# A change to a kernel

A Trainium2 kernel in Tile. Each change is traced through the code before it is run; then its result is given, and at the end why.

## The inputs

From the reference program:

~~~python
D_MODEL = 1024
BATCH = 1
SEQ = 1024
DEPTH = 1
CHUNK = 64
LEFT_CHUNKS = 8
BAND = (LEFT_CHUNKS + 1) * CHUNK
ATT_HEADS = 8
ATT_HEAD_DIM = 64
ATT_WIDTH = ATT_HEADS * ATT_HEAD_DIM
MAX_REL_DIST = 128
SGU_CHUNK = 128
SGU_GROUPS = 4
SGU_WIDTH = 512
SGU_GROUP_DIM = SGU_WIDTH // SGU_GROUPS
N_BRANCHES = 2
IN_WIDTH = 3 * ATT_WIDTH + 2 * SGU_WIDTH + N_BRANCHES * D_MODEL
D_FF = -(-(8 * D_MODEL) // (3 * 256)) * 256
EPS = 1e-6
kernel_name = "hybrid_chunk_attn_sgu_block"
_first_inputs = setup_inputs
_narrow_inputs = setup_inputs
~~~

The reference program's inputs, by name, type and shape:

~~~text
x: float32 [1, 1024, 1024]
norm_mix: float32 [1, 1024]
w_in: float32 [1, 1024, 4608]
att_rel_bias: float32 [1, 8, 257]
sgu_norm_gain: float32 [1, 512]
sgu_norm_bias: float32 [1, 512]
sgu_w: float32 [1, 4, 128, 128]
sgu_b: float32 [1, 4, 128]
w_br_att: float32 [1, 512, 1024]
w_br_sgu: float32 [1, 512, 1024]
b_gate: float32 [1, 2, 1024]
w_out: float32 [1, 1024, 1024]
norm_ffn: float32 [1, 1024]
w_ffn_in: float32 [1, 1024, 5632]
w_ffn_out: float32 [1, 2816, 1024]
norm_final: float32 [1024]
~~~

## The kernel

This version passes the check below. Parts that the changes do not touch are left out, as marked.

~~~python
from contextlib import ExitStack
import numpy as np
import concourse.bass as bass
import concourse.tile as tile
from concourse import mybir
from concourse._compat import with_exitstack
from concourse.masks import make_identity
F32 = mybir.dt.float32
F32R = mybir.dt.float32r
AF = mybir.ActivationFunctionType
OP = mybir.AluOpType
P = 128
D = 1024
S = 1024
KB = D // P
HALF = 512
NT = S // P
HEADS = 8
DH = 64
PAIRS = HEADS // 2
BANDT = 5
GROUPS = 4
DFF = 2816
FB = DFF // P
PARTS = 3
LAST = FB - 6 * PARTS
EPS = 1e-6
NEG = -1e30
GELU_A = 0.044715
GELU_C = 0.7978845608028654
@with_exitstack
def encoder_block(ctx: ExitStack, tc: tile.TileContext, xT, w_in, w_v, w_vs, w_att, w_sgu, w_out,
                  w_ffn_in, w_ffn_out, rel, sgu_wT, sgu_rows, sgu_b, vecs, out):
    nc = tc.nc
    PSUM = bass.MemoryType.PSUM
    const = ctx.enter_context(tc.tile_pool(name="const", bufs=1))
    slots = ctx.enter_context(tc.tile_pool(name="slots", bufs=36))
    wpool = ctx.enter_context(tc.tile_pool(name="wpool", bufs=2))
    tmps = ctx.enter_context(tc.tile_pool(name="tmps", bufs=5))
    small = ctx.enter_context(tc.tile_pool(name="small", bufs=4))
    dram = ctx.enter_context(tc.tile_pool(name="dram", bufs=1, space=bass.MemoryType.DRAM))
    mixer = ctx.enter_context(ExitStack())
    more = mixer.enter_context(tc.tile_pool(name="more", bufs=3))
    ps_d = ctx.enter_context(tc.tile_pool(name="ps_d", bufs=3, space=PSUM))
    banks = ctx.enter_context(ExitStack())
    ps_w = banks.enter_context(tc.tile_pool(name="ps_w", bufs=1, space=PSUM))
    ctx.enter_context(tc.manual_schedule())
    def slot(name, shape=(P, S), dt=F32, pool=slots):
        return pool.tile(list(shape), dt, name=name, tag="slot")
    def tmp(name, shape=(P, HALF), dt=F32):
        return tmps.tile(list(shape), dt, name=name, tag="tmp")
    psum = {"wide": ps_w, "dense": [ps_d], "n": 0}
    def dense_ps(name):
        pools = psum["dense"]
        psum["n"] += 1
        return pools[psum["n"] % len(pools)].tile([P, HALF], F32, name=name, tag="dense")
    def wide_ps(name, tag, shape=(P, S)):
        if psum["wide"] is None:
            return dense_ps(name)
        return psum["wide"].tile(list(shape), F32, name=name, tag=tag)
    units = []
    def block(name, src, cols, keep=None):
        units.append(dict(name=name, src=src, cols=cols, keep=keep))
        return units[-1]
    state = {"dma": 0, "split": 0}
    def two_slots(name, pool=slots):
        return [slot(f"{name}_{part}", dt=F32R, pool=pool) for part in ("hi", "lo")]
    def hi_lo_slot(name):
        t = slot(name, (P, 2, HALF), F32R)
        return t[:, 0], t[:, 1]
    def weight_parts(name, pool=wpool):
        return [pool.tile([P, D], F32R, name=f"{name}_{part}", tag=part) for part in ("hi", "lo")]
    def dma_to(n):
        while state["dma"] < min(n, len(units)):
            u = units[state["dma"]]
            u["raw"] = wpool.tile([P, u["cols"]], F32, name=u["name"] + "_raw", tag="raw")
            nc.sync.dma_start(u["raw"], u["src"])
            state["dma"] += 1
    def split_to(n):
        while state["split"] < min(n, len(units)):
            u = units[state["split"]]
            dma_to(state["split"] + 1)
            u["hi"], u["lo"] = (u["keep"] or weight_parts)(u["name"])
            u["hi"], u["lo"] = u["hi"][:, :u["cols"]], u["lo"][:, :u["cols"]]
            nc.scalar.copy(u["hi"], u["raw"])
            nc.gpsimd.tensor_tensor(out=u["lo"], in0=u["raw"], in1=u["hi"].bitcast(F32), op=OP.subtract)
            state["split"] += 1
    def begin(u):
        n = units.index(u)
        split_to(n + 1)
        dma_to(n + 3)
        split_to(n + 2)
    def split(dst, src, lo_engine=None):
        hi, lo = dst
        nc.scalar.copy(hi, src)
        (lo_engine or nc.gpsimd).tensor_tensor(out=lo, in0=src, in1=hi.bitcast(F32), op=OP.subtract)
    def passes(u, k, rhs):
        hi, lo = rhs
        wh, wl = u["hi"][:, k * P:(k + 1) * P], u["lo"][:, k * P:(k + 1) * P]
        return ((wh, hi), (wh, lo), (wl, hi))
    def half_unit(u, rhs, s, ps):
        kc = len(rhs)
        for k in range(kc):
            for i, (w, x) in enumerate(passes(u, k, rhs[k])):
                nc.tensor.matmul(ps, w, x[:, s], start=k == 0 and i == 0, stop=k == kc - 1 and i == 2)
                yield
    pending = []
    def late_ops(keep, n=None):
        while len(pending) > keep and n != 0:
            if next(pending[0], 0) == 0:
                pending.pop(0)
            elif n is not None:
                n -= 1
    def dense(u, rhs, evac):
        begin(u)
        for half in range(2):
            ps = dense_ps(f"{u['name']}_{half}")
            s = slice(half * HALF, (half + 1) * HALF)
            late_ops(1)
            yield from half_unit(u, rhs, s, ps)
            ops = evac(half, s, ps)
            if ops is not None:
                pending.append(ops)
    def drain(*gens):
        for g in gens:
            for _ in g:
                pass
    qw, kw, uw = {}, {}, {}
    for j in range(PAIRS):
        qw[j] = block(f"wq{j}", w_in[j], D)
        kw[j] = block(f"wk{j}", w_in[4 + j], D)
        if j == 0:
            vw = [block(f"wv{i}", w_v[i], D, keep=two_slots) for i in range(4)]
    for g in range(GROUPS):
        uw[g] = block(f"wu{g}", w_in[8 + g], D)
    gw = {}
    bw = {}
    for b, wb in enumerate((w_att, w_sgu)):
        for j in range(KB):
            gw[b, j] = block(f"wg{b}_{j}", w_in[12 + 8 * b + j], D)
            bw[b, j] = block(f"wb{b}_{j}", wb[j], HALF)
            if b == 0 and j == 1:
                vsw = [block(f"wvs{i}", w_vs[i], D, keep=lambda n, i=i: two_slots(n, late if i < 3 else more)) for i in range(4)]
    ow = [[block(f"wo{half}_{j}", w_out[j], D) for j in range(KB)] for half in range(2)]
    vec = const.tile([P, 40], F32, name="vec")
    nc.scalar.dma_start(vec, vecs)
    g_mix, g_ffn, g_fin, b_gate = vec[:, 0:8], vec[:, 8:16], vec[:, 16:24], vec[:, 24:40]
    ident = const.tile([P, P], F32, name="ident")
    make_identity(nc, ident)
    ones = const.tile([P, 1], F32, name="ones")
    nc.gpsimd.memset(ones, 1.0)
    minus_half = const.tile([P, NT], F32, name="minus_half")
    nc.gpsimd.memset(minus_half, -0.5)
    def inverse_rms(name, ss, n):
        a = small.tile([P, n], F32, name=name + "_a", tag="rms_a")
        y = small.tile([P, n], F32, name=name + "_y", tag="rms_y")
        t = small.tile([P, n], F32, name=name + "_t", tag="rms_t")
        nc.vector.tensor_scalar(a, ss, 1.0 / D, EPS, op0=OP.mult, op1=OP.add)
        return newton(y, a, t)
    def newton(y, a, t):
        nc.gpsimd.tensor_tensor(out=y, in0=a, in1=minus_half[:, :a.shape[1]], op=OP.pow)
        nc.vector.scalar_tensor_tensor(t, y, -0.5, y, op0=OP.mult, op1=OP.mult)
        nc.vector.tensor_tensor(out=t, in0=t, in1=a, op=OP.mult)
        nc.vector.scalar_tensor_tensor(y, t, 1.5, y, op0=OP.add, op1=OP.mult)
        return y
    def sum_features(name, acc, n, tag="v"):
        ps = wide_ps(name, tag, (P, HALF if tag == "v" else S))
        for i in range(n):
            nc.tensor.matmul(ps[:, i:i + 1], acc[:, i * P:(i + 1) * P], ones, start=True, stop=True)
        return ps[:, :n]
    def spread(cols, ps, n):
        for i in range(n):
            nc.tensor.transpose(ps[:, i * P:(i + 1) * P], cols[:, i:i + 1].to_broadcast([P, P]), ident)
    xg = []
    acc = slot("acc")
    def load_x(k):
        xk = slot(f"x{k}")
        nc.sync.dma_start(xk, xT[k * P:(k + 1) * P, :])
        hi, lo = slot(f"xh{k}", dt=F32R), slot(f"xl{k}", dt=F32R)
        xg.append((hi, lo))
        nc.scalar.activation(hi, xk, AF.Copy, scale=g_mix[:, k:k + 1])
        return xk
    def square_x(k, xk):
        hi, lo = xg[k]
        nc.vector.scalar_tensor_tensor(lo, xk, g_mix[:, k:k + 1], hi.bitcast(F32), op0=OP.mult, op1=OP.subtract)
        q = acc if k == 0 else slot(f"xq{k}")
        nc.scalar.activation(q, xk, AF.Square)
        if k:
            nc.vector.tensor_tensor(out=acc, in0=acc, in1=q, op=OP.add)
    def load_first(u, c0, c1):
        s = slice(c0, c1)
        if c0 == 0:
            for part in ("raw", "hi", "lo"):
                u[part] = wpool.tile([P, D], F32 if part == "raw" else F32R, name=u["name"] + part, tag=part)
        nc.sync.dma_start(u["raw"][:, s], u["src"][:, s])
        nc.scalar.copy(u["hi"][:, s], u["raw"][:, s])
        nc.gpsimd.tensor_tensor(out=u["lo"][:, s], in0=u["raw"][:, s], in1=u["hi"][:, s].bitcast(F32), op=OP.subtract)
    warm = small.tile([P, 1], F32, name="warm", tag="warm", bufs=1)
    nc.scalar.activation(warm, ones, AF.Square)
# ... lines 200 to 208 left out
    for k in range(2, KB):
        square_x(k, load_x(k))
        if k >= 6:
            split_to(k - 3)
    dma_to(6)
    split_to(6)
    first = [dense_ps("q0a"), dense_ps("q0b"), dense_ps("k0a"), wide_ps("k0b", "v", (P, HALF))]
    for k in range(KB):
        for i, u in enumerate((qw[0], kw[0])):
            for n, (w, x) in enumerate(passes(u, k, xg[k])):
                for half in range(2):
                    nc.tensor.matmul(first[2 * i + half], w, x[:, half * HALF:(half + 1) * HALF],
                                     start=k == 0 and n == 0, stop=k == KB - 1 and n == 2)
    ss = sum_features("ss1", acc, NT, "t")
    def project(ps, pieces, t):
        for k in range(KB):
            u, i = pieces[k // 2], k % 2
            wh, wl = (u[part][:, i * HALF:(i + 1) * HALF] for part in ("hi", "lo"))
            hi, lo = (x[:, t * P:(t + 1) * P] for x in xg[k])
            for n, (a, b) in enumerate(((hi, wh), (hi, wl), (lo, wh))):
                nc.tensor.matmul(ps, a, b, start=k == 0 and n == 0, stop=k == KB - 1 and n == 2)
                yield
    dma_to(6)
    split_to(6)
    v = [(slot(f"vh{i}", (P, 2, HALF), F32R), slot(f"vl{i}", (P, 2, HALF), F32R)) for i in range(NT // 2)]
    rstd = slot("rstd")
    rstd_tok = const.tile([P, NT], F32, name="rstd_tok")
    def head_operands(j):
        return {n: slot(f"{n}{j}", dt=F32R) for n in ("qa", "qb", "ka", "kb", "kl")}
    def q_evac(o):
        def evac(half, s, ps):
            t = tmp("qt")
            nc.vector.scalar_tensor_tensor(t, ps, DH ** -0.5, rstd[:, s], op0=OP.mult, op1=OP.mult)
            yield 1
            nc.scalar.copy(o["qa"][:DH, s], t[:DH])
            yield 1
            nc.scalar.copy(o["qb"][DH:, s], t[DH:])
            yield 1
            nc.gpsimd.tensor_tensor(out=o["qa"][DH:, s], in0=t[:DH], in1=o["qa"][:DH, s].bitcast(F32), op=OP.subtract)
            nc.gpsimd.tensor_tensor(out=o["qb"][:DH, s], in0=t[DH:], in1=o["qb"][DH:, s].bitcast(F32), op=OP.subtract)
        return evac
    def k_evac(o):
        def evac(half, s, ps):
            t = tmp("kt")
            nc.vector.tensor_tensor(out=t, in0=ps, in1=rstd[:, s], op=OP.mult)
            yield 1
            nc.scalar.copy(o["ka"][:DH, s], t[:DH])
            yield 1
            nc.scalar.copy(o["kb"][DH:, s], t[DH:])
            yield 1
            nc.vector.tensor_copy(o["ka"][DH:, s], o["ka"][:DH, s].bitcast(F32))
            yield 1
            nc.vector.tensor_copy(o["kb"][:DH, s], o["kb"][DH:, s].bitcast(F32))
            yield 1
            for n, r in (("ka", slice(0, DH)), ("kb", slice(DH, P))):
                nc.gpsimd.tensor_tensor(out=o["kl"][r, s], in0=t[r], in1=o[n][r, s].bitcast(F32), op=OP.subtract)
        return evac
    nc.vector.tensor_copy(rstd_tok, inverse_rms("rms1", ss, NT))
    qk = {0: head_operands(0)}
    for i in range(NT // 2):
        ps = wide_ps(f"v{i}", "st"[i % 2], (P, 2, HALF))
        for n in range(2):
            drain(project(ps[:, n], vw, 2 * i + n))
            if i == 0 and n == 0:
                ps2 = wide_ps("rstd1", "t")
                spread(rstd_tok, ps2, NT)
                nc.scalar.copy(rstd, ps2)
        if i:
            dma_to(6 + i)
            split_to(5 + i)
        if i == 0:
            for evac, tiles in ((q_evac(qk[0]), first[:2]), (k_evac(qk[0]), first[2:])):
                for half in range(2):
                    drain(evac(half, slice(half * HALF, (half + 1) * HALF), tiles[half]))
        for n in range(2):
            t = 2 * i + n
            hi, lo = (x[:, n] for x in v[i])
            nc.scalar.activation(hi, ps[:, n], AF.Copy, scale=rstd_tok[:, t:t + 1])
            nc.vector.scalar_tensor_tensor(lo, ps[:, n], rstd_tok[:, t:t + 1], hi.bitcast(F32),
                                           op0=OP.mult, op1=OP.subtract)
    att = [slot(f"att{j}", pool=more if j else slots) for j in range(PAIRS)]
    biases = {}
    band = BANDT * P
    def load_bias(h):
        b = apool.tile([P, band], F32, name=f"bias{h}", tag="bias", bufs=4)
        nc.sync.dma_start(b[:, 3 * P:], rel[h])
        nc.gpsimd.tensor_copy(b[:, :3 * P], b[:, 3 * P:3 * P + 1].to_broadcast([P, 3 * P]))
        nc.gpsimd.memset(b[DH:, :64], NEG)
        nc.gpsimd.memset(b[:DH, band - 64:], NEG)
        biases[h] = b
    steps = [(2 * j + n, (t + 4 * n) % NT) for j in range(PAIRS) for t in range(NT) for n in range(2)]
    live = {}
    def scores(i):
        h, t = steps[i]
        nb = min(t + 1, BANDT)
        w = nb * P
        k0 = (t + 1) * P - w
        o = qk[h // 2]
        q, k, r = ((o["qa"], o["ka"], slice(0, DH)), (o["qb"], o["kb"], slice(DH, P)))[h % 2]
        parts = 2 if nb == BANDT else 1
        c = w // parts
        ps = wide_ps(f"s{i}", "s", (P, 2, HALF))
        qs = slice(t * P, (t + 1) * P)
        for a in range(parts):
            ks = slice(k0 + a * c, k0 + (a + 1) * c)
            nc.tensor.matmul(ps[:, a, :c], q[:, qs], k[:, ks], start=True, stop=False)
            nc.tensor.matmul(ps[:, a, :c], q[r, qs], o["kl"][r, ks], start=False, stop=True)
        p = apool.tile([P, band], F32, name=f"p{i}", tag="p")
        low, tot, inv = (small.tile([P, 1], F32, name=f"{n}{i}", tag=n) for n in ("low", "tot", "inv"))
        bias = biases[h][:, band - w:]
        nc.vector.tensor_tensor_reduce(
            out=p[:, :w].rearrange("p (a c) -> p a c", a=parts), in0=ps[:, :parts, :c],
            in1=bias.rearrange("p (a c) -> p a c", a=parts), scale=-1.0, scalar=3e38,
            op0=OP.add, op1=OP.min, accum_out=low)
        live[i] = dict(p=p[:, :w], low=low, tot=tot, inv=inv, nb=nb)
    def exponents(i):
        e = live[i]
        nc.scalar.activation(e["p"], e["p"], AF.Exp, bias=e["low"], scale=-1.0, accum_out=e["tot"])
        nc.vector.reciprocal(e["inv"], e["tot"])
        nc.vector.tensor_scalar(e["p"], e["p"], e["inv"], None, op0=OP.mult)
    def turn(i):
        e = live[i]
        ps = wide_ps(f"t{i}", "t")
        for b in range(e["nb"]):
            nc.tensor.transpose(ps[:, b * P:(b + 1) * P], e["p"][:, b * P:(b + 1) * P], ident)
        w = e["nb"] * P
        hi, lo = (apool.tile([P, band], F32R, name=f"pt{n}{i}", tag=f"pt{n}") for n in "hl")
        nc.scalar.copy(hi[:, :w], ps[:, :w])
        nc.vector.tensor_tensor(out=lo[:, :w], in0=ps[:, :w], in1=hi[:, :w].bitcast(F32), op=OP.subtract)
        e["pt"] = (hi, lo)
    def values(i):
        h, t = steps[i]
        e = live.pop(i)
        hi, lo = e["pt"]
        ps = wide_ps(f"o{i}", "v", (P, HALF))[:DH, :P]
        nb = e["nb"]
        for b in range(nb):
            kt = t - nb + 1 + b
            vh, vl = (x[:, kt % 2, h * DH:(h + 1) * DH] for x in v[kt // 2])
            bs = slice(b * P, (b + 1) * P)
            for n, (x, y) in enumerate(((vh, hi), (vh, lo), (vl, hi))):
                nc.tensor.matmul(ps, x, y[:, bs], start=b == 0 and n == 0, stop=b == nb - 1 and n == 2)
        r = slice((h % 2) * DH, (h % 2) * DH + DH)
        nc.vector.tensor_copy(att[h // 2][r, t * P:(t + 1) * P], ps)
    def project_pair(j):
        qk[j] = head_operands(j)
        yield from dense(qw[j], xg, q_evac(qk[j]))
        yield from dense(kw[j], xg, k_evac(qk[j]))
    def gelu_ops(x):
        a = tmp("gelu")
        def cubic():
            nc.scalar.activation(a, x, AF.Square)
            yield 1
            nc.vector.tensor_scalar(a, a, GELU_A, 1.0, op0=OP.mult, op1=OP.add)
            yield 1
            nc.gpsimd.tensor_tensor(out=a, in0=a, in1=x, op=OP.mult)
            yield 1
        def rest(dst):
            nc.scalar.activation(a, a, AF.Tanh, scale=GELU_C)
            yield 1
            nc.vector.scalar_tensor_tensor(dst, a, 1.0, x, op0=OP.add, op1=OP.mult)
            yield 1
        return cubic, rest
    gu = []
    def project_u(g):
        gu.append(slot(f"gu{g}"))
        def evac(half, s, ps):
            x = tmp("ux")
            nc.vector.tensor_tensor(out=x, in0=ps, in1=rstd[:, s], op=OP.mult)
            yield 1
            cubic, rest = gelu_ops(x)
            yield from cubic()
            yield from rest(gu[g][:, s])
        yield from dense(uw[g], xg, evac)
    def take(gen, n):
        for _ in range(n):
            if next(gen, 0) == 0:
                return
    with tc.tile_pool(name="apool", bufs=2) as apool:
        load_bias(0)
        load_bias(1)
        filler = iter(())
        for i in range(len(steps) + 2):
            if i % (2 * NT) == 0 and i < len(steps):
                drain(filler)
                late_ops(0)
                j = i // (2 * NT) + 1
                filler = project_pair(j) if j < PAIRS else (x for g in range(GROUPS) for x in project_u(g))
            share = 8 if i < 2 or i >= len(steps) else 3 if j < PAIRS else 5
            if i < len(steps):
                if i % NT == 4 and j < PAIRS:
                    load_bias(2 * j + i // NT % 2)
                scores(i)
            take(filler, share)
            late_ops(0, 1)
            if 1 <= i <= len(steps):
                turn(i - 1)
            if i < len(steps):
                exponents(i)
            take(filler, share)
            late_ops(0, 1 if j < PAIRS else 2)
            if i >= 2:
                values(i - 2)
        drain(filler)
        late_ops(0)
    late = mixer.enter_context(tc.tile_pool(name="late", bufs=6))
    vh = []
    rows = slot("rows", (P, 2, HALF))
    nc.sync.dma_start(rows, sgu_rows.partition_broadcast(P))
    mix = slot("mix", (P, 2, GROUPS, P), pool=more)
    nc.sync.dma_start(mix[:, 0], sgu_wT)
    nc.sync.dma_start(mix[:, 1], sgu_b.partition_broadcast(P))
    for g in range(GROUPS):
        nc.gpsimd.affine_select(out=mix[:, 0, g], in_=mix[:, 0, g], pattern=[[1, P]], compare_op=OP.is_ge,
                                fill=0.0, base=0, channel_multiplier=-1)
    def gate_values():
        split_to(units.index(vsw[-1]) + 1)
        vh.extend(slot(f"vs{i}", (P, 2, HALF)) for i in range(NT // 2))
        agg = small.tile([P, NT, 2], F32, name="agg", tag="agg", bufs=1)
        scale = small.tile([P, NT], F32, name="lnr", tag="lnr", bufs=1)
        rest = {}
        def gelu_end(t):
            y = vh[t // 2][:, t % 2]
            drain(rest.pop(t)(y))
            stats = small.tile([P, 6], F32, name=f"stats{t}", tag="stats")
            nc.vector.bn_stats(stats, y)
            nc.vector.bn_aggr(agg[:, t], stats)
        def deviations(t0, n):
            a, s = (small.tile([P, n], F32, name=f"ln{x}{t0}", tag=f"ln{x}") for x in "as")
            r = scale[:, t0:t0 + n]
            nc.vector.tensor_scalar(a, agg[:, t0:t0 + n, 1], 0.25, EPS, op0=OP.mult, op1=OP.add)
            newton(r, a, s)
            nc.vector.tensor_scalar(r, r, 0.5, None, op0=OP.mult)
        def normalize(t):
            y = vh[t // 2][:, t % 2]
            nc.vector.scalar_tensor_tensor(y, y, agg[:, t, 0:1], rows[:, 0], op0=OP.subtract, op1=OP.mult)
            nc.vector.scalar_tensor_tensor(y, y, scale[:, t:t + 1], rows[:, 1], op0=OP.mult, op1=OP.add)
        for t in range(NT):
            ps = dense_ps(f"vs{t}")
            drain(project(ps, vsw, t))
            x = tmp("vsx")
            nc.scalar.activation(x, ps, AF.Copy, scale=rstd_tok[:, t:t + 1])
            cubic, rest[t] = gelu_ops(x)
            drain(cubic())
            if t:
                gelu_end(t - 1)
            if t == 4:
                deviations(0, 4)
            if t > 4:
                normalize(t - 5)
                after = units.index(vsw[-1]) + 1
                dma_to(after + t - 4)
                split_to(after + t - 5)
        normalize(3)
        yield 1
        gelu_end(NT - 1)
        yield 1
        deviations(4, 4)
        yield 1
        for t in range(4, NT):
            normalize(t)
            yield 1
    sgu = []
    def mix_positions(g):
        pair = two_slots(f"sgu{g}", late if g < 3 else more)
        sgu.append(pair)
        mp = wide_ps(f"mix{g}", "st"[g % 2], (P, NT, P))
        for t in range(NT):
            nc.tensor.matmul(mp[:, t], vh[t // 2][:, t % 2, g * P:(g + 1) * P], mix[:, 0, g], start=True, stop=True)
        for half in range(2):
            s = slice(half * HALF, (half + 1) * HALF)
            m = tmp("mixed")
            nc.vector.tensor_tensor(out=m.rearrange("p (n t) -> p n t", n=4), in0=mp[:, 4 * half:4 * half + 4],
                                    in1=mix[:, 1, g][:, None, :].to_broadcast([P, 4, P]), op=OP.add)
            nc.vector.scalar_tensor_tensor(m, m, 0.5, gu[g][:, s], op0=OP.mult, op1=OP.mult)
            split([d[:, s] for d in pair], m)
    attT = []
    for j in range(PAIRS):
        attT.append(two_slots(f"attT{j}"))
        split(attT[j], att[j], nc.vector)
    m0, merged = [], ([], [])
    def gate_evac(b, j, gate):
        def evac(half, s, ps):
            gate[half] = tmp("gate")
            nc.vector.tensor_tensor(out=gate[half], in0=ps, in1=rstd[:, s], op=OP.mult)
            nc.scalar.activation(gate[half], gate[half], AF.Sigmoid, bias=b_gate[:, 8 * b + j:8 * b + j + 1])
        return evac
    def branch_evac(b, j, gate):
        def evac(half, s, ps):
            if b:
                merged[half].append(hi_lo_slot(f"merged{half}_{j}"))
            elif half == 0:
                m0.append(slot(f"m0_{j}"))
            if b == 0:
                nc.vector.tensor_tensor(out=m0[j][:, s], in0=ps, in1=gate[half], op=OP.mult)
                return
            last = j == KB - 1
            if last and half:
                split_to(units.index(ow[0][1]) + 1)
            m = tmp("merged")
            nc.vector.tensor_tensor(out=m, in0=ps, in1=gate[half], op=OP.mult)
            (nc.vector if last else nc.gpsimd).tensor_tensor(out=m, in0=m, in1=m0[j][:, s], op=OP.add)
            split(merged[half][j], m, nc.vector)
        return evac
    ending = iter(())
    for b, rhs in enumerate((attT, sgu)):
        for j in range(KB):
            gate = {}
            for n, _ in enumerate(dense(gw[b, j], xg, gate_evac(b, j, gate))):
                if n % 6 == 5:
                    next(ending, 0)
            drain(dense(bw[b, j], rhs, branch_evac(b, j, gate)))
            if b == 0 and j == 1:
                ending = gate_values()
                next(ending)
            if b == 0 and 2 <= j < 2 + GROUPS:
                mix_positions(j - 2)
    mixer.close()
    banks.close()
    ps_f = ctx.enter_context(tc.tile_pool(name="ps_f", bufs=5, space=PSUM))
    psum.update(wide=None, dense=[ps_d] * 3 + [ps_f] * 5, n=-1)
    ffn = ctx.enter_context(ExitStack())
    fpool = ffn.enter_context(tc.tile_pool(name="fpool", bufs=2))
    def ftmp(name):
        return fpool.tile([P, HALF], F32, name=name, tag="ftmp", bufs=6)
    h = []
    h_dram = dram.tile([KB, P, S], F32, name="h_dram")
    act_dram = dram.tile([FB, P, S], F32, name="act_dram")
    halves = (slice(0, HALF), slice(HALF, S))
    def add_squares(acc, x, first, engine):
        if first:
            nc.scalar.activation(acc, x, AF.Square)
            return
        q = tmp("sq")[:, :x.shape[1]]
        nc.scalar.activation(q, x, AF.Square)
        engine.tensor_tensor(out=acc, in0=acc, in1=q, op=OP.add)
    def residual(j):
        if j < KB:
            h.append(slot(f"h{j}"))
            nc.sync.dma_start(h[j], xT[j * P:(j + 1) * P, :])
    def operand(name):
        return [[slot(f"{name}{part}{i}", (P, 2, HALF), F32R) for i in range(2)] for part in "hl"]
    def put(name, k, src, lo_engine):
        split([x[k // 2][:, k % 2] for x in right[name]], src, lo_engine)
    right = {}
    exact = [slot(f"exact{i}", (P, 2, HALF)) for i in range(KB // 2)]
    def normed(k, s, bc, dst):
        nc.vector.scalar_tensor_tensor(dst, h[k][:, s], g_ffn[:, k:k + 1], bc, op0=OP.mult, op1=OP.mult)
    AHEAD = 4
    order = [("1", 0)] + [x for f in range(1, AHEAD) for x in (("1", f), ("2", f - 1))] + [("2", AHEAD - 1)]
    for f in range(FB):
        order += [("5", f)] * (f == 0 or f >= AHEAD) + [("6", f), ("3", f), ("7", f)]
        if f + 1 < AHEAD:
            order += [("5", f + 1), ("4", f)]
# ... lines 563 to 566 left out
    moving = {"1": "b11", "2": "b21", "3": "b22", "4": "t4", "5": "t1", "6": "t2", "7": "t3"}
    raws, sums, parts, state_f = {}, {}, {}, {"next": 0}
    def load_raw(f, i):
        name = f"f{'gu'[i]}{f}"
        pool = (fpool, wpool)[i if f < 2 else 1 - f % 2]
        t = slot(name) if 2 <= f < AHEAD else pool.tile([P, D], F32, name=name, tag="raw")
        nc.sync.dma_start(t, w_ffn_in[i * FB + f])
        raws.setdefault(f, []).append(t)
    def load_pair(f):
        if f < FB:
            load_raw(f, 0)
            load_raw(f, 1)
    def combine(name, op, x, y):
        t = fpool.tile([P, HALF], F32, name=name, tag="sum", bufs=3)
        nc.vector.tensor_tensor(out=t, in0=x, in1=y, op=op)
        return t
    def prepare_to(n):
        while state_f["next"] < min(n, len(order)):
            i = state_f["next"]
            p, f = order[i]
            if i % 2 == 0:
# ... lines 588 to 597 left out
            else:
                src = {"1": g0, "2": g1, "4": u1}[p]
            c = slice(i % 2 * HALF, (i % 2 + 1) * HALF)
            split([x[:, c] for x in parts[i // 2]], src)
            if (p, f) == ("7", 1):
                load_pair(5)
            if p == "4" and (f == 1 or f > 3):
                load_pair(4 if f == 1 else f + 2)
            state_f["next"] += 1
    acc = [ftmp("acc0"), ftmp("acc1")]
    residual(0)
    stream = [(half, j) for half in range(2) for j in range(KB)]
    begin(ow[0][0])
    for n, (half, j) in enumerate(stream):
        s = halves[half]
        if half == 0:
            residual(j + 1)
        ps = dense_ps(f"wo{half}_{j}")
        drain(half_unit(ow[half][j], merged[half], halves[0], ps))
        if n + 1 < len(stream):
            begin(ow[stream[n + 1][0]][stream[n + 1][1]])
        if n == KB + 3:
# ... lines 620 to 637 left out
        if half == 1:
            nc.sync.dma_start(h_dram[j], h[j])
            for k in ((), (0,), (1, 2), (3, 4), (5, 6), (7,), (), ())[j]:
# ... lines 641 to 643 left out
                blk = exact[k // 2][:, k % 2]
                normed(k, halves[0], bc, blk)
                put(name, k % 4, blk, nc.vector)
    live = {}
    def product(i):
# ... lines 649 to 655 left out
        for k in range(4):
            hi, lo = (x[k // 2][:, k % 2] for x in right[moving[p]])
            ws = slice(k * P, (k + 1) * P)
            for n, (w, x) in enumerate(((wh, hi), (wh, lo), (wl, hi))):
                nc.tensor.matmul(e[name], w[:, ws], x, start=first and k == 0 and n == 0,
                                 stop=k == 3 and n == 2, skip_group_check=True)
        if i % 2:
            del parts[i // 2]
    def store_act(f, half, x):
        nc.sync.dma_start(act_dram[f][:, halves[half]], x)
    def collect(i):
        p, f = order[i]
        e = live[f]
        if p == "1":
            if f < 2:
                e["sg"] = [ftmp(f"p1_{f}"), ftmp(f"g0_{f}")]
            else:
                t = slot(f"sg{f}", (P, 2, HALF))
                e["sg"] = [t[:, 0], t[:, 1]]
            nc.scalar.copy(e["sg"][0], e["c1"])
        elif p == "2":
            nc.scalar.activation(e["sg"][1], e["c1"], AF.Silu)
        elif p == "5":
            e["p15"] = ftmp(f"p15_{f}")
            nc.scalar.copy(e["p15"], e["c3"])
            nc.gpsimd.tensor_tensor(out=e["p15"], in0=e["p15"], in1=e["sg"][0], op=OP.add)
        elif p == "6":
            e["g"] = tmp(f"g{f}")
# ... lines 684 to 687 left out
        elif p == "7":
            u = tmp(f"u1_{f}")
            nc.vector.tensor_tensor(out=u, in0=e["c2"], in1=e["p15"], op=OP.add)
            nc.vector.tensor_tensor(out=u, in0=u, in1=e["g"], op=OP.mult)
            store_act(f, 1, u)
        else:
            u = tmp(f"u0_{f}")
            nc.vector.tensor_tensor(out=u, in0=e["c2"], in1=e["sg"][0], op=OP.add)
            nc.vector.tensor_tensor(out=u, in0=u, in1=e["sg"][1], op=OP.mult)
            store_act(f, 0, u)
            del live[f]
    b12, t12, b22 = [], [], []
    def at(tiles, k):
        return tiles[k // 2][:, k % 2]
    def fill(tiles, name):
        tiles.extend(slot(f"{name}{i}", (P, 2, HALF)) for i in range(2))
    def put_low(low):
        engine, lo, src, hi = low.pop(0)
        engine.tensor_tensor(out=lo, in0=src, in1=hi, op=OP.subtract)
    def other_operands(bc):
        low = []
        def put_later(name, k, src):
            hi, lo = (x[k // 2][:, k % 2] for x in right[name])
            nc.scalar.copy(hi, src)
            low.append((nc.vector if k % 2 else nc.gpsimd, lo, src, hi.bitcast(F32)))
            if len(low) > 1:
                put_low(low)
        fill(b12, "b12")
        fill(t12, "t12")
        right["t1"] = operand("t1")
        for k in range(4):
            normed(k, halves[1], bc, at(b12, k))
            nc.vector.tensor_tensor(out=at(t12, k), in0=at(b12, k), in1=at(exact, k), op=OP.subtract)
            put_later("t1", k, at(t12, k))
            yield 1
        fill(b22, "b22f")
        right["t2"] = operand("t2")
        for k in range(4):
            normed(4 + k, halves[1], bc, at(b22, k))
            nc.vector.tensor_tensor(out=at(t12, k), in0=at(b22, k), in1=at(t12, k), op=OP.subtract)
            put_later("t2", k, at(t12, k))
# ... lines 729 to 733 left out
        for name, tiles, x, y in (("t3", b12, b22, b12), ("t4", exact[2:], exact[2:], t12)):
# ... lines 735 to 740 left out
    others = iter(())
    last_pair = order.index(("4", FB - 2))
    for i in range(last_pair - 5):
        prepare_to(i + 4)
# ... lines 745 to 750 left out
        if i == 1:
            bc = dense_ps("bc2_1")
            spread(cols, bc, 4)
            others = other_operands(bc)
        take(others, (0, 2, 1, 2, 1, 2, 2, 2, 2, 3, 2, 2)[i] if i < 12 else 2)
    order_g = [(0, 0, "1")] + [x for r in range(1, 4) for x in ((0, r, "1"), (0, r - 1, "2"))] + [(0, 3, "2")]
    order_g += [(c, r, p) for c in range(PARTS) for r in range(4) for p in ("1652734" if c else "65734")]
    fo = [block(f"fo{j}", w_ffn_out[j][:, PARTS * 6 * P:], LAST * P, keep=hi_lo_slot) for j in range(KB)]
    staged, right_g, act = {}, {}, {}
    W3 = 3 * P
    def stage_act(f):
        staged[f] = slot(f"stage{f}")
        nc.sync.dma_start(staged[f], act_dram[f])
    def operands_g(c):
        low = []
        one, two = ([staged.pop(6 * c + 3 * i + k) for k in range(3)] for i in range(2))
        x = {n: [t[:, halves[h]] for t in ts] for n, ts, h in
             (("b11", one, 0), ("b12", one, 1), ("b21", two, 0), ("b22", two, 1))}
        x.update(t1=x["b11"], t2=x["b11"], t3=x["b12"], t4=x["b21"])
        sums = dict(t1=("b12", "b11"), t2=("b22", "t1"), t3=("b22", "b12"), t4=("b21", "t2"))
        n = 0
        for name in ("b11", "t1", "t2", "b21", "t3", "b22", "t4") if c else ("b11", "b21", "t1", "t2", "t3", "b22", "t4"):
            right_g[c, name] = []
            for k in range(3):
# ... lines 775 to 778 left out
                hi, lo = hi_lo_slot(f"{name}_{c}_{k}")
                right_g[c, name].append((hi, lo))
                nc.scalar.copy(hi, src)
                low.append((nc.vector if n % 3 == 2 else nc.gpsimd, lo, src, hi.bitcast(F32)))
                n += 1
                if len(low) > 1:
                    put_low(low)
                yield 1
        put_low(low)
    rows_g, parts_g, sums_g, state_g = {}, {}, {}, {"next": 0}
    def load_rows(n):
        c, r = n // 4, n % 4
        if c < PARTS:
            rows_g[c, r] = []
            for j in (2 * r, 2 * r + 1):
                t = slot(f"fo{c}_{j}") if r % 2 or n == 2 else wpool.tile([P, D], F32, name=f"fo{c}_{j}", tag="raw")
                nc.sync.dma_start(t[:, :2 * W3], w_ffn_out[j][:, c * 2 * W3:(c + 1) * 2 * W3])
                rows_g[c, r].append(t)
    def prepare_g(n):
        while state_g["next"] < min(n, len(order_g)):
            i = state_g["next"]
            c, r, p = order_g[i]
            s_g = sums_g.setdefault(r, {})
            (a11, a12), (a21, a22) = ((t[:, :W3], t[:, W3:2 * W3]) for t in rows_g[c, r])
            def combine(name, op, x, y):
                t = tmp(f"{name}_{i}")[:, :W3]
                nc.vector.tensor_tensor(out=t, in0=x, in1=y, op=op)
                return t
# ... lines 807 to 813 left out
            else:
                src = {"1": a11, "2": a12, "4": a22, "5": s_g.get("s1")}[p]
            t = wpool.tile([P, D], F32R, name=f"g{i}", tag=("hi", "lo")[i % 2])
            parts_g[i] = t[:, :W3], t[:, HALF:HALF + W3]
            split(parts_g[i], src)
            if p == "4":
                load_rows(4 * c + r + 2 if c else {0: 4, 3: 5}.get(r, 4 * PARTS))
            state_g["next"] += 1
    moving_g = {"1": "b11", "2": "b21", "3": "b22", "4": "t4", "5": "t1", "6": "t2", "7": "t3"}
    banks_g = {}
    def product_g(i):
        c, r, p = order_g[i]
        name, first = {"1": ("c1", True), "2": ("c1", False), "5": ("c3", True), "3": ("c3", False),
                       "6": ("c2", True), "7": ("c2", False), "4": ("c2", False)}[p]
        if first:
            banks_g[name, r] = dense_ps(f"{name}_{c}_{r}")
        wh, wl = parts_g.pop(i)
        for k, (hi, lo) in enumerate(right_g[c, moving_g[p]]):
            ws = slice(k * P, (k + 1) * P)
            for n, (w, x) in enumerate(((wh, hi), (wh, lo), (wl, hi))):
                nc.tensor.matmul(banks_g[name, r], w[:, ws], x, start=first and k == 0 and n == 0,
                                 stop=k == 2 and n == 2, skip_group_check=True)
# ... lines 836 to 840 left out
        name, row, half = {"1": ("c1", None, None), "2": ("c1", 0, 0), "5": ("c3", 1, 1), "3": ("c3", 0, 1),
                           "6": ("c2", 0, 1), "7": ("c2", 1, 1), "4": ("c2", 1, 0)}[p]
# ... lines 843 to 848 left out
    def split_act(f):
        act[f] = two_slots(f"act{f}")
        split(act[f], staged.pop(f), nc.vector)
# ... lines 852 to 864 left out
        take(coming, 2 if order[i] in (("5", FB - 1), ("6", FB - 1), ("3", FB - 1)) else 1)
# ... lines 866 to 873 left out
    gpool = ctx.enter_context(tc.tile_pool(name="gpool", bufs=1))
    h_all = gpool.tile([P, KB, S], F32, name="h_all", tag="h")
    h = [h_all[:, j] for j in range(KB)]
    first_g = gpool.tile([P, 4, HALF], F32, name="first_g", tag="first")
# ... lines 878 to 893 left out
        take(coming, 2 if i in (1, 3, 5, 6, 7, 8, 9, 10, 18, 22) else 1)
# ... lines 895 to 905 left out
        ps = wide_ps(f"ss3_{i}", "v")
# ... lines 907 to 912 left out
        ps = dense_ps(f"bc3_{i}")[:, :b - a]
        spread(cols, ps, n)
        rstd = tmp(f"rstd3_{i}")[:, :b - a]
# ... lines 916 to 945 left out
def _blocks(w):
    k, n = w.shape[0] // P, w.shape[1] // P
    return np.ascontiguousarray(w.reshape(k, P, n, P).transpose(2, 1, 0, 3).reshape(n, P, k * P))
def _pieces(w):
    return np.ascontiguousarray(w.reshape(4, 2, P, HALF).transpose(0, 2, 1, 3).reshape(4, P, 2 * HALF))
def kernel(**inputs):
# ... lines 952 to 954 left out
    w_in = a["w_in"][0]
# ... lines 956 to 975 left out
    aps = {n[3:]: nc.dram_tensor(n, v.shape, mybir.dt.from_np(v.dtype), kind="ExternalInput").ap()
           for n, v in arrays.items()}
    out = nc.dram_tensor("out", (D, S), F32, kind="ExternalOutput").ap()
# ... lines 979 to 983 left out
~~~

## The check

Each version is built for the chip and then run in the instruction-level simulator with its race detector on. The run must end, and the outputs must be finite and agree with the reference within bounds. A version can fail by a data race, a semaphore race, a deadlock, NaN or inf, wrong values, a read of memory that it has not written, or a refusal by the build. The simulator fills memory that was never written with NaN and refuses most reads of bytes that still belong to an earlier tile. Tile gives a tile its slot at its first write; tiles of one tag take their slots in the order in which the code first writes them, while other ready work may be reordered; a deadlock over slots is found when the kernel is built.

## Change 1, to the kernel above

~~~diff
--- before.py
+++ after.py
@@ -1,4 +1,5 @@
 from contextlib import ExitStack
+from itertools import chain
 import numpy as np
 import concourse.bass as bass
 import concourse.tile as tile
@@ -24,6 +25,7 @@
 FB = DFF // P
 PARTS = 3
 LAST = FB - 6 * PARTS
+SHARES = (((5, 4), (5, 4)), ((5, 4), (5, 4)), ((3, 3), (3, 3)), ((5, 4), (5, 4)))
 EPS = 1e-6
 NEG = -1e30
 GELU_A = 0.044715
@@ -40,7 +42,7 @@
     small = ctx.enter_context(tc.tile_pool(name="small", bufs=4))
     dram = ctx.enter_context(tc.tile_pool(name="dram", bufs=1, space=bass.MemoryType.DRAM))
     mixer = ctx.enter_context(ExitStack())
-    more = mixer.enter_context(tc.tile_pool(name="more", bufs=3))
+    more = mixer.enter_context(tc.tile_pool(name="more", bufs=4))
     ps_d = ctx.enter_context(tc.tile_pool(name="ps_d", bufs=3, space=PSUM))
     banks = ctx.enter_context(ExitStack())
     ps_w = banks.enter_context(tc.tile_pool(name="ps_w", bufs=1, space=PSUM))
@@ -49,6 +51,7 @@
         return pool.tile(list(shape), dt, name=name, tag="slot")
     def tmp(name, shape=(P, HALF), dt=F32):
         return tmps.tile(list(shape), dt, name=name, tag="tmp")
+    halves = (slice(0, HALF), slice(HALF, S))
     psum = {"wide": ps_w, "dense": [ps_d], "n": 0}
     def dense_ps(name):
         pools = psum["dense"]
@@ -131,8 +134,8 @@
         kw[j] = block(f"wk{j}", w_in[4 + j], D)
         if j == 0:
             vw = [block(f"wv{i}", w_v[i], D, keep=two_slots) for i in range(4)]
-    for g in range(GROUPS):
-        uw[g] = block(f"wu{g}", w_in[8 + g], D)
+        for g in {1: (0,), 2: (1,), 3: (2, 3)}.get(j, ()):
+            uw[g] = block(f"wu{g}", w_in[8 + g], D)
     gw = {}
     bw = {}
     for b, wb in enumerate((w_att, w_sgu)):
@@ -286,7 +289,7 @@
             nc.scalar.activation(hi, ps[:, n], AF.Copy, scale=rstd_tok[:, t:t + 1])
             nc.vector.scalar_tensor_tensor(lo, ps[:, n], rstd_tok[:, t:t + 1], hi.bitcast(F32),
                                            op0=OP.mult, op1=OP.subtract)
-    att = [slot(f"att{j}", pool=more if j else slots) for j in range(PAIRS)]
+    att = []
     biases = {}
     band = BANDT * P
     def load_bias(h):
@@ -371,7 +374,7 @@
         return cubic, rest
     gu = []
     def project_u(g):
-        gu.append(slot(f"gu{g}"))
+        gu.append(slot(f"gu{g}", pool=more if g < 2 else slots))
         def evac(half, s, ps):
             x = tmp("ux")
             nc.vector.tensor_tensor(out=x, in0=ps, in1=rstd[:, s], op=OP.mult)
@@ -380,6 +383,11 @@
             yield from cubic()
             yield from rest(gu[g][:, s])
         yield from dense(uw[g], xg, evac)
+    early = []
+    def early_gate(half, s, ps):
+        if not early:
+            early.append(slot("early"))
+        nc.vector.tensor_tensor(out=early[0][:, s], in0=ps, in1=rstd[:, s], op=OP.mult)
     def take(gen, n):
         for _ in range(n):
             if next(gen, 0) == 0:
@@ -392,21 +400,23 @@
             if i % (2 * NT) == 0 and i < len(steps):
                 drain(filler)
                 late_ops(0)
-                j = i // (2 * NT) + 1
-                filler = project_pair(j) if j < PAIRS else (x for g in range(GROUPS) for x in project_u(g))
-            share = 8 if i < 2 or i >= len(steps) else 3 if j < PAIRS else 5
+                j = i // (2 * NT)
+                att.append(slot(f"att{j}", pool=more if j in (1, 2) else slots))
+                filler = chain(*((project_pair(1), project_u(0)), (project_pair(2), project_u(1)), (project_pair(3),),
+                                 (project_u(2), project_u(3), dense(gw[0, 0], xg, early_gate)))[j])
+            share = SHARES[j][i % 2]
             if i < len(steps):
-                if i % NT == 4 and j < PAIRS:
-                    load_bias(2 * j + i // NT % 2)
+                if i % NT == 4 and j + 1 < PAIRS:
+                    load_bias(2 * j + 2 + i // NT % 2)
                 scores(i)
-            take(filler, share)
+            take(filler, share[0])
             late_ops(0, 1)
             if 1 <= i <= len(steps):
                 turn(i - 1)
             if i < len(steps):
                 exponents(i)
-            take(filler, share)
-            late_ops(0, 1 if j < PAIRS else 2)
+            take(filler, share[1])
+            late_ops(0, 1 + (j == PAIRS - 1))
             if i >= 2:
                 values(i - 2)
         drain(filler)
@@ -415,13 +425,13 @@
     vh = []
     rows = slot("rows", (P, 2, HALF))
     nc.sync.dma_start(rows, sgu_rows.partition_broadcast(P))
-    mix = slot("mix", (P, 2, GROUPS, P), pool=more)
+    mix = slot("mix", (P, 2, GROUPS, P))
     nc.sync.dma_start(mix[:, 0], sgu_wT)
     nc.sync.dma_start(mix[:, 1], sgu_b.partition_broadcast(P))
-    for g in range(GROUPS):
-        nc.gpsimd.affine_select(out=mix[:, 0, g], in_=mix[:, 0, g], pattern=[[1, P]], compare_op=OP.is_ge,
-                                fill=0.0, base=0, channel_multiplier=-1)
     def gate_values():
+        for g in range(GROUPS):
+            nc.gpsimd.affine_select(out=mix[:, 0, g], in_=mix[:, 0, g], pattern=[[1, P]], compare_op=OP.is_ge,
+                                    fill=0.0, base=0, channel_multiplier=-1)
         split_to(units.index(vsw[-1]) + 1)
         vh.extend(slot(f"vs{i}", (P, 2, HALF)) for i in range(NT // 2))
         agg = small.tile([P, NT, 2], F32, name="agg", tag="agg", bufs=1)
@@ -514,15 +524,24 @@
     for b, rhs in enumerate((attT, sgu)):
         for j in range(KB):
             gate = {}
-            for n, _ in enumerate(dense(gw[b, j], xg, gate_evac(b, j, gate))):
-                if n % 6 == 5:
+            if b or j:
+                for n, _ in enumerate(dense(gw[b, j], xg, gate_evac(b, j, gate))):
+                    if (b, j) == (0, 1) and n % 12 == 11:
+                        split_to(units.index(vsw[n // 12]) + 1)
+                    if n % 9 == 8:
+                        next(ending, 0)
+            else:
+                for half, s in enumerate(halves):
+                    gate[half] = early[0][:, s]
+                    nc.scalar.activation(gate[half], gate[half], AF.Sigmoid, bias=b_gate[:, :1])
+            for n, _ in enumerate(dense(bw[b, j], rhs, branch_evac(b, j, gate))):
+                if n % 9 == 8:
                     next(ending, 0)
-            drain(dense(bw[b, j], rhs, branch_evac(b, j, gate)))
             if b == 0 and j == 1:
                 ending = gate_values()
                 next(ending)
-            if b == 0 and 2 <= j < 2 + GROUPS:
-                mix_positions(j - 2)
+            if b == 0 and 3 <= j < 3 + GROUPS:
+                mix_positions(j - 3)
     mixer.close()
     banks.close()
     ps_f = ctx.enter_context(tc.tile_pool(name="ps_f", bufs=5, space=PSUM))
@@ -534,7 +553,6 @@
     h = []
     h_dram = dram.tile([KB, P, S], F32, name="h_dram")
     act_dram = dram.tile([FB, P, S], F32, name="act_dram")
-    halves = (slice(0, HALF), slice(HALF, S))
     def add_squares(acc, x, first, engine):
         if first:
             nc.scalar.activation(acc, x, AF.Square)
~~~

### Trace

1. The hunks, in order.
 - The import of `chain` and the `SHARES` table affect pacing only.
 - `more` goes from 3 to 4 buffers of 4096 bytes.
 - `halves` is defined earlier.
 - The `wu` units move between the q/k units in `units`.
 - `att` becomes a list filled per period: att0 and att3 in `slots`, att1 and att2 in `more`.
 - gu0 and gu1 go to `more`; gu2 and gu3 stay in `slots`.
 - `early_gate` adds one slot, `early`.
 - The attention loop gets a new filler, new shares and a re-based `j`.
 - `mix` moves from `more` to `slots`, and its `affect_select` loop (spelled `affine_select` in the code) moves into `gate_values`.
 - The gate/branch loop uses `early` for (0,0), splits the vsw units inside gate (0,1), advances `ending` every 9th matmul, and calls `mix_positions(j - 3)` for j = 3..6 instead of `j - 2` for j = 2..5.
 - The old `halves` line goes away.

2. Does the space still fit? In the attention phase:
 - slots 36*4096 = 147456, wpool 6*4096 = 24576, tmps 5*2048 = 10240, more 16384.
 - apool 10*2560 = 25600. The sum is 224256.
 - const is about 768 and the visible small tags about 1280, which gives about 226304 of 229376 (224 KiB).

 The passing code later holds slots, wpool and tmps together with gpool's 32768 + 8192, so 223232 plus the same small pools. That already exceeds the 208 KiB that the Trainium skill's SBUF page calls usable, so the builder's limit is evidently higher. The new attention total is 1024 bytes above that one. No printed line closes this exactly, but a refusal looks unlikely. With `late` the sum is 147456+24576+10240+16384+24576 = 223232.

3. Unit order against consumption. The list is wq0, wk0, wv0-3, wq1, wk1, wu0, wq2, wk2, wu1, wq3, wk3, wu2, wu3, wg0_0, wb0_0, wg0_1, wb0_1, wvs0-3. The fillers use wq1 wk1 wu0 / wq2 wk2 wu1 / wq3 wk3 / wu2 wu3 wg0_0. The orders match, so the two wpool buffers per tag rotate as before. `dense(gw[0,0])` calls `split_to(n + 2)`, which reaches wb0_0, and `dma_to(n + 3)`, which reaches wg0_1. The keep lambda that names `late` is not called before `late` exists.

4. Does `chain(*(...)[j])` start the wrong work? All the members are generators, so building the unused ones runs nothing. Period 0 has 96 + 48 = 144 matmul yields against 16*9; period 2 has 96 against 16*6. `drain(filler)` and `late_ops(0)` at each boundary cover any remainder before `qk[j]` is read. `load_bias(2 * j + 2 + ...)` with the re-based j gives biases 2..7, as before.

5. Is `att[h // 2]` there when it is read? `values(i - 2)` touches pair j or j-1, and both are appended by then. In the tail, i = 64 and 65, j stays 3. That holds.

6. Slots during attention. The base is xg 16 + rstd 1 + v 8 = 25.
 - Period 0: + qk0 5 + qk1 5 + att0 = 36.
 - Periods 1 and 2: two sets of qk and att0, again 36.
 - Period 3: 25 + qk3 5 + att0 + att3 + gu2 + gu3 + early = 35.

 `more` holds gu0, att1, gu1 and att2: four of four. All fit.

7. PSUM and tmp in period 3. `early_gate` returns None after reading its bank at once, while `late_ops(1)` leaves at most one older evacuation pending. That is at most two unread dense banks of three. A GELU evacuation holds two tmps. `early[0][:, s]` is written for both halves before the Sigmoid reads it. The VectorE multiply takes one PSUM and one SBUF input, which is legal.

8. `more` after attention. The attT splits free att1 and att2, then vsw3 hi/lo take those two buffers beside gu0 and gu1. sgu3 comes after vsw3 is dead. `late` takes vsw0-2 (six), later sgu0-2. The `split_to(units.index(vsw[n // 12]) + 1)` calls run at n = 11, 23, 35 and 47, giving indices 0..3. These close.

9. Are `mix` and `ending` ordered? `affine_select` runs in the first `next(ending)`, after the DMA into `mix`, and Tile orders the pair. For (0,2) the nexts fall at n = 8, 17, 26, 35, 44 of the gate: gelu_end(7), deviations, normalize 4, 5, 6. The one at n = 8 of the branch is normalize(7). So `vh` is complete before `mix_positions(0)` at j = 3, and `rows` is dead before m0_2's first write, which follows the 12th branch matmul.

10. Slots in the b = 0 loop. Lasting: xg 16, rstd 1, attT 8 = 25. Besides these come gu2, gu3, mix, rows, early, vs and m0.
 - j=0: 25 + gu2, gu3, mix, rows = 29; early makes 30; m0_0 makes 31; early is then dead: 30.
 - j=1: m0_1 gives 31, then vs0-3 give 35.
 - j=2: rows is freed (34), m0_2 gives 35.
 - j=3: m0_3 gives 36. Then `mix_positions(0)` runs. It reads gu0, which lives in `more`, so no slot is freed.
 - j=4: m0_4 needs a 37th slot.

11. Is that count right? The same count on the passing version at j = 4: 25 + gu2, gu3 (mix 0 and 1 already done) + vs 4 + m0 5 = 36, and at j = 3: 25 + gu1..3 + 4 + 4 = 36. It meets 36 exactly and never exceeds it. The new version at j = 4 is 25 + gu2, gu3 + mix + vs 4 + m0 5 = 37. The extra one is `mix`; delaying the mixing by one j and moving gu0/gu1 out of `slots` means nothing offsets it.

12. Can anything free a slot ahead of m0_4? xg and rstd are read up to gate (1,7), and attT up to branch (0,7). vs and mix are read up to `mix_positions(3)` after j = 6, m0 up to b = 1. gu2 is freed only by `mix_positions(2)`, after j = 5. Could that be pulled forward? Its multiply uses a `tmp`, and tmps are first written in code order, behind the gate tiles of j = 5. The dense tag has three banks. Both halves of wb0_4 stay unread while m0_4 waits, wg0_5 half 0 takes the third, and half 1 finds none. Under `tc.manual_schedule()` VectorE stays at `m0_4`'s multiply and does not read wg0_5 half 0, so half 1's gate tmp is never written, and neither are the mixed tmps after it. The cycle closes: m0_4 waits for a slot that only work behind it releases.

13. Weighing. The data paths, orders and operand rules that changed hold up. The SBUF total is the only earlier risk and is probably fine. The slot shortage at m0_4 is certain on every schedule and would be found when the build assigns slots. The forecast is a deadlock over the `slot` tag.

Verdict before the run: it deadlocks (chance of passing: 5 in 100).

### Result

The version deadlocked.

~~~text
DeadlockException: Deadlock detected!
Tile m0_4_4418 (needed by I-4419, InstTensorTensor from kernel.py::513) is waiting for a slot of tag 'slot' of pool 'slots' (bufs=36); all of that tag's slots are held by attT0_hi_3618, attT0_lo_3619, attT1_hi_3622, attT1_lo_3623, attT2_hi_3626, attT2_lo_3627, attT3_hi_3630, attT3_lo_3631, gu2_2828, gu3_3057, m0_0_3655, m0_1_3768, m0_2_4203, m0_3_4300, mix_3615, rstd_326, vs0_3788, vs1_3789, vs2_3790, vs3_3791, xh0_99, xh1_118, xh2_133, xh3_142, xh4_151, xh5_160, xh6_169, xh7_184, xl0_100, xl1_119, xl2_134, xl3_143, xl4_152, xl5_161, xl6_170, xl7_185.
Tile wb0_6_raw_4517 (needed by I-4518, InstDMACopy from kernel.py::80) is waiting for a slot of tag 'raw' of pool 'wpool' (bufs=2); all of that tag's slots are held by wb0_5_raw_4399, wg0_6_raw_4455.
Tile wg0_5_1_4489 (needed by I-4490, InstMatmult from kernel.py::108) is waiting for a slot of tag 'dense' of pool 'ps_d' (bufs=3); all of that tag's slots are held by wb0_4_0_4405, wb0_4_1_4420, wg0_5_0_4461.
If the tiles on a line above must be live at the same time, raise bufs= for their tag or give some of them another tag.
  line 997, in kernel: with tile.TileContext(nc) as tc:
~~~

## Trying a fix

Steps 10 and 11 found it: the first line's 36 holders of `slot` include `mix`, `gu2` and `gu3`, and `m0_4` is the 37th. The `dense` and `raw` lines follow from it, as step 12 shows. Mixing must release slots earlier, so groups 2 and 3 go first.

~~~diff
--- before.py
+++ after.py
@@ -479,8 +479,8 @@
             normalize(t)
             yield 1
-    sgu = []
+    sgu = {}
     def mix_positions(g):
         pair = two_slots(f"sgu{g}", late if g < 3 else more)
-        sgu.append(pair)
+        sgu[g] = pair
         mp = wide_ps(f"mix{g}", "st"[g % 2], (P, NT, P))
         for t in range(NT):
@@ -541,6 +541,6 @@
                 ending = gate_values()
                 next(ending)
-            if b == 0 and 3 <= j < 3 + GROUPS:
-                mix_positions(j - 3)
+            if b == 0 and 2 <= j < 2 + GROUPS:
+                mix_positions(j % GROUPS)
     mixer.close()
     banks.close()
~~~

Groups 2, 3, 0, 1 are mixed after j = 2..5. The settled slot counts are then 34, 34, 35 and, after `m0_5`, 36; the last mixing releases `mix` and `vs0` to `vs3`. `ending` reaches normalize(7) at n = 8 of branch (0,2), before the first mixing. Integer keys keep `rhs[k]` in group order, and `sgu3` takes the buffers of the dead `vsw[3]` beside gu0 and gu1. The SBUF total, or a fault further on, remains the risk. Chance of passing: 87 in 100.

The patched version passed the check.

The run confirms that the patch cures the fault for the check; the patched version was not run on a chip. It gives up the change's one-trip delay of the mixing. Reordering under `j - 3` would still need 37 slots at j = 6, and no run tested either part alone. Putting `mix` in another pool is also conceivable, but `more` and `late` have no buffer free for it over its whole life. "as step 12 shows" is true of the `dense` line only: step 12 never names `raw`.

## Why change 1 failed

Tile releases a slot only after the last access to its tile, so a mixing call before the last helps `m0` only if the `gu` tile that it reads lies in `slots`. The last call releases `mix` and `vs0` to `vs3` as well. Before the change `mix` stood in `more`, and groups 0 and 1, whose `gu` tiles were in `slots`, were mixed before j=4. That kept the count at exactly 36.

On a chip. The build stops while the instructions are being ordered, so no program exists and nothing reaches a chip.

The trace in hindsight. Steps 10 to 12 decided it.

One clause of step 11 is false: "delaying the mixing by one j" as part of why nothing offsets `mix`. At j=4 the old timing would have mixed only groups 0 and 1, whose tiles are now in `more`, so the count is 37 either way. With the groups in their old order, the timing first changes the count at j=5. In the patched version, which mixes groups 2 and 3 first, both the order and the earlier timing count.

Step 2 rested on a guess about the builder's limit. The patched version keeps the same pool sizes and passes, which settles that doubt for the build. The 208 KiB of the Trainium skill's SBUF page is 212992 bytes, below even the passing kernel's 223232, so the build did not hold this kernel to that figure.

To carry over. When tiles move between pools of fixed size or their last readers move later, list the live tiles of the full tag at each loop trip. Count as freed only what the readers already issued release in that same pool.
